# A change to a kernel

A Trainium2 kernel in raw Bass. Each change is traced through the code before it is run; then its result is given, and at the end why.

## The inputs

From the reference program:

~~~python
D_MODEL = 1024
BATCH = 1
SEQ = 256
DEPTH = 1
DEC_BATCH = 8
DEC_SEQ = 8
PAST_LEN = 2048
PAGE_SIZE = 128
SSD_D_INNER = D_MODEL
SSD_HEADDIM = 64
SSD_HEADS = SSD_D_INNER // SSD_HEADDIM
SSD_GROUPS = 2
SSD_STATE = 128
SSD_CONV = 4
SSD_CHUNK = 128
SSD_CONV_DIM = SSD_D_INNER + 2 * SSD_GROUPS * SSD_STATE
S5_WIDTH = D_MODEL
S5_GROUP = 16
S5_GROUPS = S5_WIDTH // S5_GROUP
S5_STATE = 64
IN_PROJ_SPLITS = (
    SSD_D_INNER,
    SSD_D_INNER + SSD_CONV_DIM,
    SSD_D_INNER + SSD_CONV_DIM + SSD_HEADS,
    SSD_D_INNER + SSD_CONV_DIM + SSD_HEADS + S5_WIDTH,
    SSD_D_INNER + SSD_CONV_DIM + SSD_HEADS + S5_WIDTH + D_MODEL,
)
IN_PROJ_DIM = SSD_D_INNER + SSD_CONV_DIM + SSD_HEADS + S5_WIDTH + 2 * D_MODEL
MEM_LEN = 256
MEM_HEADS = 4
MEM_HEAD_DIM = D_MODEL // MEM_HEADS
MOE_GROUPS = 4
MOE_EXPERTS_PER_GROUP = 8
MOE_TOP_K = 2
MOE_D_FF = D_MODEL // 2
NORM_EPS = 1e-6
kernel_name = 'hybrid_ssd_s5_memxattn_hmoe_step'
~~~

The reference program's inputs, by name, type and shape:

~~~text
x_prompt: float32 [1, 256, 1024]
x_sample: float32 [8, 8, 1024]
state_conv: float32 [1, 8, 3, 1536]
state_ssd: float32 [1, 8, 16, 64, 128]
state_s5_re: float32 [1, 8, 64, 64]
state_s5_im: float32 [1, 8, 64, 64]
cache_mem_k: float32 [1, 8, 256, 4, 256]
cache_mem_v: float32 [1, 8, 256, 4, 256]
mem_prompt: float32 [1, 256, 1024]
norm_mix_g: float32 [1, 1024]
w_in: float32 [1, 1024, 5648]
conv_w: float32 [1, 4, 1536]
conv_b: float32 [1, 1536]
ssd_dt_bias: float32 [1, 16]
ssd_a_log: float32 [1, 16]
ssd_d: float32 [1, 16]
ssd_norm_g: float32 [1, 1024]
w_ssd_branch: float32 [1, 1024, 1024]
s5_lambda_re: float32 [1, 64, 64]
s5_lambda_im: float32 [1, 64, 64]
s5_log_step: float32 [1, 64]
s5_b_re: float32 [1, 64, 64, 16]
s5_b_im: float32 [1, 64, 64, 16]
s5_c_re: float32 [1, 64, 16, 64]
s5_c_im: float32 [1, 64, 16, 64]
s5_d: float32 [1, 1024]
w_glu: float32 [1, 1024, 2048]
b_glu: float32 [1, 2048]
w_mix_out: float32 [1, 1024, 1024]
norm_mem_q_g: float32 [1, 1024]
norm_mem_kv_g: float32 [1, 1024]
w_mem_q: float32 [1, 1024, 1024]
w_mem_k: float32 [1, 1024, 1024]
w_mem_v: float32 [1, 1024, 1024]
w_mem_o: float32 [1, 1024, 1024]
norm_ffn_g: float32 [1, 1024]
w_router_group: float32 [1, 1024, 4]
b_router_group: float32 [1, 4]
w_router_expert: float32 [1, 1024, 32]
b_router_expert: float32 [1, 32]
w_exp_gate: float32 [1, 4, 8, 1024, 512]
w_exp_up: float32 [1, 4, 8, 1024, 512]
w_exp_down: float32 [1, 4, 8, 512, 1024]
norm_final_g: float32 [1024]
~~~

## The kernel

This version passes the check below. Parts that the changes do not touch are left out, as marked.

~~~python
from contextlib import ExitStack
import concourse.bass as bass
from concourse import mybir
F32 = mybir.dt.float32
F32R = mybir.dt.float32r
I32 = mybir.dt.int32
ACT = mybir.ActivationFunctionType
ALU = mybir.AluOpType
AX = mybir.AxisListType
P = 128
D = 1024
KT = D // P
NP, NS = 256, 64
T = NP + NS
NB, LS = 8, 8
ROWS = (128, 128, 64)
NC = 3
# ... lines 18 to 22 left out
NST = S5G * S5N // P
# ... lines 24 to 59 left out
def phase_extras(i):
    x = {"U3": [f"W{i}"]}
    if i + 1 < NQ:
        x["U2" if i == 0 else "U1"] = [f"X{i + 1}.0"]
        x.setdefault("U3" if i == 0 else "U2", []).insert(0, f"X{i + 1}.1")
# ... lines 65 to 83 left out
HST = NST // 2
COL = {"z": 0, "xbc": D, "dt": D + CD, "u5": D + CD + HEADS, "ga": D + CD + HEADS + D, "gb": D + CD + HEADS + 2 * D}
V_MIX, V_SSD, V_Q, V_KV, V_FFN, V_D5, V_GLU, V_CW, V_CB = 0, 8, 16, 24, 32, 40, 48, 64, 112
BLOCKS = (
# ... lines 88 to 96 left out
    + [("gv0", "w_glu", 0), ("gg0", "w_glu", D), ("gv1", "w_glu", BLK), ("gg1", "w_glu", D + BLK)]
# ... lines 98 to 105 left out
for _name, _, _ in BLOCKS[SPLIT0:]:
# ... lines 107 to 115 left out
def plan():
    j = ["par"]
    j += [f"x{k}" for k in range(5)] + ["rx", "x5", "u50"]
# ... lines 119 to 138 left out
    for c in range(NC):
        j += [f"tr{c}0", f"tr{c}1", f"tb{c}", f"cb{c}"]
# ... lines 141 to 173 left out
        j += [f"o{u}{c}" for c in range(NC - (u == 3))]
        if u:
            j += [f"ft{2 * u - 2}", f"ft{2 * u - 1}"]
    j += [f"o3{NC - 1}", "ft6", "ft7", "lg", "rk"]
# ... lines 178 to 189 stand in the diff
    "whi wlo hn_hi hn_lo yb_hi yb_lo u5_hi u5_lo mrg_hi mrg_lo q_hi q_lo ao_hi ao_lo diag rsb ssq rsn tn wrg nmax prn nmax_s pexp_s sb_full ob_full osb zeroed lgT rt_lg nm rt_a rt_e rt_m rt_d rt_x window npass "
    "raw_rest unit_done half_done hg rsf fys sil hid sel selw side4 side5 side6 side7 got4 got5 got6 got7 y_a y_b pass_done fy "
        "out_kv out_s5 out_st0 out_st1 out_st2 out_st3 out_hl ss_fin out_y out_y0"
).split()
def layer(nc, a, o):
    ctx = ExitStack()
    with ctx:
        def sb(name, shape, dt=F32):
            return ctx.enter_context(nc.sbuf_tensor(name, shape, dt))
        def sem(name):
            return ctx.enter_context(nc.semaphore(name))
# ... lines 201 to 209 left out
        def w(at, *dims):
            n = 1
            for d in dims:
                n *= d
            v = work[:, at:at + n]
            return view(v, dims)
# ... lines 216 to 227 left out
        ident = sb("ident", [P, P])
        ones = sb("ones", [P, P])
        upto = sb("upto", [P, P])
        before = sb("before", [P, P])
        upto_s = sb("upto_s", [NS, NB, LS])
        same_s = sb("same_s", [NS, NB, LS])
        iota = sb("iota", [P, P + 1])
        half2 = sb("half2", [P, 2])
# ... lines 236 to 247 left out
        lpow = of_early(2, Q + 1, NST)
        slp = of_early(2, NST)
        vec = sb("vec", [P, 124])
        lam = of_early(104)
        hglu = sb("hglu", [P, KT])
        e = sb("e", [P, 8, 2, NST])
        s5p = sb("s5p", [P, 16, NST])
# ... lines 255 to 261 left out
        ss = sb("ss", [P, 5])
# ... lines 263 to 273 left out
        psum = [ctx.enter_context(nc.psum_tensor(f"bank{i}", [P, 512], F32)) for i in range(8)]
# ... lines 275 to 279 left out
        def bank(job):
            return psum[BANK[job][0]]
        def got(eng, job):
            b, turn = BANK[job]
            eng.wait_ge(full[b], turn + 1)
        def done(eng, job):
            b, turn = BANK[job]
            eng.wait_ge(free[b], turn + 1)
        def emptied(ins, job):
            ins.then_inc(free[BANK[job][0]], 1)
# ... lines 290 to 297 left out
        xt = r(0, NC, D)
        hnT = w(0, KT, T)
        u5T = w(2560, Q, KT, NCK)
        kT = w(5120, KT, MEM)
        vm = w(7168, 2, D)
        xn = [w(5120, D), w(6144, D)]
# ... lines 304 to 310 stand in the diff
        lsrow = w(12928, 2)
        dd8 = w(12930, 2)
        xcT = w(9216, CT, T)
        mnT = w(13056, KT, MEM)
# ... lines 315 to 319 left out
        sin = view(ring[:, 21504:24064], (2, NST, NCK))
        memraw = view(ring[:, 21504:23552], (2, D))
        yT = [view(ring[:, 21504 + 1024 * i:22528 + 1024 * i], (Q, 4, 2, S5K)) for i in range(2)]
        sls = view(ring[:, 24064:24576], (2, NB * NST))
        kbd = [view(ring[:, 17408:21504], (4, Q, P)), w(13056, 4, Q, P)]
        bx = w(15104, 2, NST, 2, S5K)
        btmp = w(15104, HST, Q, S5K)
        cn = w(17152, 2, NST, S5K)
        ug = w(18176, 8, KT * NCK)
        bnat = w(20736, 2, NST, S5K)
        bb = w(21760, 2, NST, S5K)
        hprev = w(20736, 2, NST, NCK)
        h0s = w(23296, 2, NB, NST)
        rot = w(9216, 2, NST, PCK)
        rottmp = w(11264, 2, NST, 16)
        rm = w(12032, NST, PCK)
        slt = w(11520, NB, NST)
# ... lines 337 to 342 left out
        kout = w(13056, 2, D)
        s5out = w(15104, 6, P)
        ncout = w(16128, CD)
        xdt = r(0, NC, D)
        wx = r(3072, NC, D)
# ... lines 348 to 350 left out
        s0T = r(11264, D)
        hl = r(8192, D)
# ... lines 353 to 371 left out
        h = w(20736, NC, D)
# ... lines 373 to 385 left out
        kv = [view(slots[5], (2, 2, D)), view(ring[:, 8192:12288], (2, 2, D)), w(9216, 2, 2, D)]
# ... lines 387 to 396 left out
        xs = [w(3072 + D * i, KT, EX, ES) for i in range(2)]
# ... lines 398 to 402 left out
        hsq = w(3072, D)
        hhT = w(7168, 4, EX, ES)
        ysb = w(7680, D)
# ... lines 406 to 418 left out
        fy = [w(1024 * i, D) for i in range(NC)]
# ... lines 420 to 426 left out
        def read_passes(eng, reg):
            eng.wait_ge(s["npass"], 1)
            eng.reg_load(reg, np_i[0:1, 0:1])
        def by_chunk(v):
# ... lines 431 to 438 stand in the diff
            sp.dma_start(dd8[0:KT], a["ssd_d"][0].rearrange("(s h) -> s h", h=2)).then_inc(s["ld_par"], 16)
            def load_block(n):
                name, weight, c0 = BLOCKS[n]
                m = n - STAT_SLOTS
# ... lines 443 to 462 left out
            sp.dma_start(memraw, a["mem_prompt"][0].rearrange("(c p) d -> p c d", p=P)).then_inc(s["ld_mem"], 16)
            for ri, name in enumerate(("s5_b_re", "s5_b_im")):
                small(bnat[:, ri], a[name][0].rearrange("(s h) n k -> (h n) s k", h=2), "ld_b")
            load_block(1)
            for ri, name in enumerate(("state_s5_re", "state_s5_im")):
                small(st_nat[:, ri], a[name][0].rearrange("(r b) (s h) n -> (b s) r (h n)", r=2, h=2), "ld_s5")
            small(cv_nat[0:3 * NB], a["state_conv"][0].rearrange("b t n -> (b t) n"), "ld_s5")
            for ri, name in enumerate(("s5_c_re", "s5_c_im")):
                for h_ in range(2):
                    small(cnat[:, ri, :, h_], a[name][0].rearrange("(t i) k n -> (i k) t n", i=8), "ld_s5")
            load_block(BIDX["mk0"])
            sp.wait_ge(s["consts"], 1)
            small(wdt[:, :, 0:HEADS], a["w_in"][0][:, COL["dt"]:COL["dt"] + HEADS].rearrange("(k p) n -> p k n", p=P), "ld_small")
            small(wr[:, :, 0:NG], a["w_router_group"][0].rearrange("(k p) n -> p k n", p=P), "ld_small")
            small(wr[:, :, NG:], a["w_router_expert"][0].rearrange("(k p) n -> p k n", p=P), "ld_small")
            small(dtb[:, :], a["ssd_dt_bias"].to_broadcast([P, HEADS]), "ld_small")
            small(alog[:, :], a["ssd_a_log"].to_broadcast([P, HEADS]), "ld_small")
            small(rbias[:, 0:NG], a["b_router_group"].to_broadcast([P, NG]), "ld_small")
            small(rbias[:, NG:], a["b_router_expert"].to_broadcast([P, NG * NE]), "ld_small")
            small(g2[:, :], a["norm_ffn_g"][0].rearrange("(p k) -> p k", p=P), "ld_small")
# ... lines 483 to 502 left out
            for n in range(BIDX["ga1"], len(BLOCKS)):
                load_block(n)
                if BLOCKS[n][0] == "mx0":
                    sp.wait_ge(s["glu_used"], 4)
                    sp.dma_start(h[:, 0:2, :], a["x_prompt"][0].rearrange("(c p) d -> p c d", p=P)).then_inc(s["ld_h"], 16)
                    sp.dma_start(h[0:NS, 2, :], a["x_sample"].rearrange("b l d -> (b l) d")).then_inc(s["ld_h"], 16)
# ... lines 509 to 516 left out
            sp.dma_start(gfin[0], g_final[:, 0:BLK].to_broadcast([P, BLK])).then_inc(s["ld_fin"], 16)
            sp.dma_start(gfin[1], g_final[:, BLK:D].to_broadcast([P, BLK])).then_inc(s["ld_fin"], 16)
# ... lines 519 to 578 left out
        def _(pool):
            n = [0]
            def q(ins):
                n[0] += 1
                ins.then_inc(s["pool"], 1)
                pool.wait_ge(s["pool"], n[0])
# ... lines 585 to 598 stand in the diff
            keep(upto_s[:, :, :], [[-LS, NB], [0, LS]], 0, 1, 0.0)
            keep(same_s[:, :, :], [[-LS, NB], [0, LS]], 0, 1, 0.0)
# ... lines 601 to 606 stand in the diff
            q(pool.tensor_tensor(fold2[:, :], ident[:, 0:NG + NG * NE], ident[:, 64:64 + NG + NG * NE], ALU.add))
            pool.memset(wdt.rearrange("p k n -> p (k n)"), 0.0)
# ... lines 609 to 615 stand in the diff
            for k in range(1, 5):
                m = 2 ** k
                new, old = rot[:, :, :, m:2 * m], rot[:, :, :, 0:m]
                er = e[:, 3 + k, 0].unsqueeze(1).unsqueeze(3).to_broadcast([P, 2, NST, m])
                ei = e[:, 3 + k, 1].unsqueeze(1).unsqueeze(3).to_broadcast([P, 2, NST, m])
# ... lines 621 to 624 left out
            q(pool.tensor_copy(rm, s5p[:, 0].unsqueeze(2).to_broadcast([P, NST, PCK])))
            pool.memset(rm[:, :, 0:1], 0.0).then_inc(s["rtab"], 1)
            done(pool, "par")
            pool.wait_ge(s["ld_small"], 16 * 8)
            pool.tensor_tensor(wr[:, :, :], wr[:, :, :], vec[:, V_FFN:V_FFN + KT].unsqueeze(2).to_broadcast([P, KT, NG + NG * NE]),
# ... lines 630 to 632 left out
            l8 = [lpow[:, ri, 0].unsqueeze(1).to_broadcast([P, NB, NST]) for ri in range(2)]
# ... lines 634 to 648 left out
            for ri, part in enumerate(("re", "im")):
                pool.dma_start(o[part + "p"].rearrange("l b (s h) n -> (l b s) (h n)", h=2),
                               s5out[0:NST, ri]).then_inc(s["out_s5"], 16)
# ... lines 652 to 668 left out
        def _(act):
            n = [0]
            def q(ins):
                n[0] += 1
                ins.then_inc(s["act"], 1)
                act.wait_ge(s["act"], n[0])
            def rows(dst, src, sem_):
                act.dma_start(dst, src).then_inc(s[sem_], 16)
            for at, name in ((V_MIX, "norm_mix_g"), (V_SSD, "ssd_norm_g"), (V_Q, "norm_mem_q_g"), (V_KV, "norm_mem_kv_g"),
                             (V_FFN, "norm_ffn_g"), (V_D5, "s5_d"), (V_GLU, "b_glu")):
                k = a[name].shape[1] // P
                rows(vecrow[at:at + k], a[name][0].rearrange("(k p) -> k p", p=P), "ld_vec")
            rows(vecrow[V_CW:V_CB], a["conv_w"][0].rearrange("t (k p) -> (t k) p", p=P), "ld_vec")
            rows(vecrow[V_CB:124], a["conv_b"][0].rearrange("(k p) -> k p", p=P), "ld_vec")
            def sqrt_table():
                q(act.activation(tab[:, :], ones[:, 0:1], ACT.Sqrt))
# ... lines 685 to 695 stand in the diff
            act.activation(s5p[:, 0], lam[:, 2 * NST:3 * NST], ACT.Exp).then_inc(s["s5c"], 1)
            got(act, "rx")
            emptied(act.activation(rsb, bank("rx")[:, 0:T], ACT.Copy), "rx")
            act.wait_ge(s["s5w"], 2)
            act.activation(s5p[:, 3], s5p[:, 1], ACT.Exp).then_inc(s["s5c"], 1)
            act.activation(s5p[:, 0], s5p[:, 1], ACT.Exp, scale=float(Q))
            act.wait_ge(s["s5w"], 3)
            act.activation(e[:, 0, 1], s5p[:, 6], ACT.Sin)
            act.activation(e[:, 0, 0], s5p[:, 7], ACT.Sin).then_inc(s["s5c"], 1)
# ... lines 705 to 711 stand in the diff
                got(act, f"u5{m}")
                emptied(act.activation(u5T[:, :, m], by_chunk(bank(f"u5{m}")[:, 0:T]), ACT.Copy), f"u5{m}")
            got(act, "s5h")
            emptied(act.activation(h0s.rearrange("p r b s -> p (r b s)"), bank("s5h")[:, 0:512], ACT.Copy), "s5h")
# ... lines 716 to 768 left out
            for m in range(CT):
# ... lines 770 to 778 left out
                if m == 8:
                    act.wait_ge(s["ld_small"], 16 * 8)
# ... lines 781 to 812 left out
            emptied(act.activation(s5out[0:NST, 0:2].rearrange("p a n -> p (a n)"), bank("s5o0")[0:NST, 0:256], ACT.Copy), "s5o0")
# ... lines 814 to 829 left out
            for c in range(NC):
                R = ROWS[c]
                got(act, f"tb{c}")
                emptied(act.activation(btok[0:R, c].rearrange("p g n -> p (g n)"), bank(f"tb{c}")[0:R, 0:256], ACT.Copy), f"tb{c}")
            def decay(t):
                for hd in (2 * t, 2 * t + 1):
# ... lines 836 to 839 left out
                    for c in range(NC):
                        cols = slice(P * c, P * c + ROWS[c])
# ... lines 842 to 846 left out
            def rest_z(m):
                act.wait_ge(s["zf"], m - 2)
                act.activation(zT[:, m], psum[6 + (m - 3) % 2][:, 0:T], ACT.Copy).then_inc(s["ze"], 1)
# ... lines 850 to 889 left out
            for m in range(KT):
                act.wait_ge(s["y_done"], m + 1)
                act.activation(ysq[:, m], y[:, m], ACT.Square).then_inc(s["ysq"], 1)
# ... lines 893 to 947 left out
            def unit_squares(job, n0, i, c):
                R = ROWS[c]
                done(act, f"{job}{i}{c}")
                act.activation(usq[job][0:R], h[0:R, c, 256 * i:256 * (i + 1)], ACT.Square, accum_out=ssp[0:R, c, i:i + 1]).then_inc(
                    s["ssq"], 1)
                act.wait_ge(s["ssq"], n0 + NC * i + c + 1)
            def rows_hi(k):
                got(act, f"fq{k}")
                act.activation(q_hi[:, k], bank(f"fq{k}")[:, 0:T], ACT.Copy, scale=vec[:, V_Q + k:V_Q + k + 1]).then_inc(
# ... lines 957 to 988 left out
            def exps(k):
                act.wait_ge(s["nmax"], k + 1)
                emptied(act.activation(pr[k % 2], bank(f"sc{k}")[:, 0:MEM], ACT.Exp, bias=att[:, k % 2, 0:1],
                                       accum_out=att[:, k % 2, 1:2]), f"sc{k}")
            def sample_exps(b):
                act.wait_ge(s["nmax_s"], b + 1)
                act.activation(spr[b % 2], psum[6][:, 0:MEM], ACT.Exp, bias=satt[:, b % 2, 0:1],
                               accum_out=satt[:, b % 2, 1:2]).then_inc(s["pexp_s"], 1)
# ... lines 997 to 1031 left out
            sqrt_table()
# ... lines 1033 to 1039 left out
            act.activation(lgT[0:64 + NG + NG * NE], psum[6][0:64 + NG + NG * NE, 0:T], ACT.Copy).then_inc(s["rt_lg"], 1)
            act.wait_ge(s["rsn"], 1)
            for c in range(NC):
                R = ROWS[c]
# ... lines 1044 to 1050 left out
            with act.Fori(0, npass) as rr:
                def side(item):
                    b, n_ = USE[item]
                    act.wait_ge(s[f"side{b}"], rr * USES[b] + (n_ + 1))
                    return psum[b]
# ... lines 1056 to 1059 left out
                def experts_in(i):
                    r_ = 0 if i else 1
                    b = side(f"X{i}.{r_}")
# ... lines 1063 to 1065 left out
                    taken(ins, f"X{i}.{r_}")
                def gated(i):
# ... lines 1068 to 1070 left out
                    act.activation(gs, psum[0][:, :], ACT.Silu).then_inc(s["sil"], 1)
# ... lines 1072 to 1079 left out
                def outputs(i):
# ... lines 1081 to 1083 left out
                    act.activation(ysb[:, 0:BLK], psum[2][:, :], ACT.Copy).then_inc(s["y_a"], 1)
# ... lines 1085 to 1097 left out
                act.activation(tab[:, :], ones[:, 0:1], ACT.Sqrt)
                for n_, (i, c) in enumerate([(i, c) for i in range(2) for c in range(NC)]):
                    R = ROWS[c]
                    side_ = USE[f"S{NQ - 1}.{2 * c + i}"]
                    act.wait_ge(s[f"got{side_[0]}"], rr * USES[side_[0]] + (side_[1] + 1))
                    act.activation(hsq[0:R, 0:BLK], h[0:R, c, BLK * i:BLK * (i + 1)], ACT.Square,
                                   accum_out=ssp[0:R, c, i:i + 1]).then_inc(s["ss_fin"], 1)
# ... lines 1105 to 1109 left out
            for i in range(2):
                ins = act.activation(fy[NC - 1][0:NS, BLK * i:BLK * (i + 1)], hg[i][0:NS], ACT.Copy, scale=rs[0:NS, NC - 1:NC])
            ins.then_inc(s["fys"], 1)
            act.wait_ge(s["fys"], 1)
            act.dma_start(o["ys"].rearrange("b l d -> (b l) d"), fy[NC - 1][0:NS]).then_inc(s["out_y"], 16)
            act.wait_ge(s["fy"], 4)
            act.dma_start(o["yp"][0, P:NP, BLK:D], fy[1][:, BLK:D]).then_inc(s["out_y"], 16)
        @block.tensor
        def _(pe):
            at = [0]
            def take(job):
                assert PLAN[at[0]] == job, (PLAN[at[0]], job)
                at[0] += 1
                b, turn = BANK[job]
                if turn:
                    pe.wait_ge(free[b], turn)
                return psum[b]
            def end(ins, job):
                ins.then_inc(full[BANK[job][0]], 1)
            def tr(out, in_, rows=P):
                return nc.tensor.transpose(out, in_, ident[0:rows, 0:rows])
# ... lines 1131 to 1142 left out
                end(ins, job)
            def proj_tok(job, block_, src, c, R):
                b = take(job)
                wv = blk(block_)
                for k in range(KT):
# ... lines 1148 to 1178 stand in the diff
                    b = take(f"m{c}{hf}")
                    for j in range(4):
                        ins = tr(b[:, P * j:P * (j + 1)], xn[c][:, P * (4 * hf + j):P * (4 * hf + j + 1)])
                    end(ins, f"m{c}{hf}")
            b = take("u50")
# ... lines 1184 to 1196 left out
            pe.wait_ge(s["ld_s5"], 16 * 7)
            b = take("s5h")
            for ri in range(2):
                for k in range(2):
                    ins = tr(b[:, 256 * ri + P * k:256 * ri + P * (k + 1)], st_nat[:, ri, k])
            end(ins, "s5h")
            b = take("cvs")
            for k in range(CT):
                ins = tr(b[:, 24 * k:24 * k + 24], cv_nat[0:24, P * k:P * (k + 1)], 24)
            end(ins, "cvs")
            for i in range(4):
                b = take(f"ct{i}")
                for k in range(2):
                    for ri in range(2):
                        ins = tr(b[:, P * (2 * k + ri):P * (2 * k + ri + 1)],
# ... lines 1212 to 1230 left out
            for job in STAGE:
# ... lines 1232 to 1238 left out
                elif kind == "bt":
                    b = take(job)
                    pe.wait_ge(s["btab"], m // 8 + 1)
                    for k in range(2):
                        for ri in range(2):
                            st = 2 * m + k
                            ins = tr(b[:, P * (2 * k + ri):P * (2 * k + ri + 1)],
# ... lines 1246 to 1249 left out
            up = [upto[:, :], upto[:, :], upto_s[:, :, :].rearrange("p b l -> p (b l)")]
            al = [ones[:, :], ones[:, :], same_s[:, :, :].rearrange("p b l -> p (b l)")]
            for m in range(CT):
                proj("xbc", m, hnT, T)
                if m == 5:
                    b = take("dtT")
                    pe.wait_ge(s["ld_small"], 16 * 8)
# ... lines 1257 to 1260 left out
                if m == 7:
                    b = take("dt3")
                    done(pe, "dtT")
                    for c in range(NC):
                        R = ROWS[c]
                        ins = nc.tensor.matmul(b[0:R, HEADS * c:HEADS * (c + 1)], dtS[:, P * c:P * c + R], fold4[:, :], start=True, stop=True)
                    end(ins, "dt3")
                if m == 9:
                    b = take("cs")
                    pe.wait_ge(s["dt_ready"], 1)
                    for c in range(NC):
                        R = ROWS[c]
# ... lines 1273 to 1299 left out
            def chunk_sum(ft):
# ... lines 1301 to 1310 left out
                for i in range(Q):
                    ins = tr(b[:, NCK * i:NCK * (i + 1)], yT[ft % 2][0:NCK, Q - 1 - i].rearrange("p s h k -> p (s h k)"), NCK)
# ... lines 1313 to 1322 left out
            for m in range(2):
                for hf in range(2):
                    b = take(f"ko{m}{hf}")
                    for j in range(4):
                        ins = tr(b[:, P * j:P * (j + 1)], kT[:, 4 * hf + j, P * m:P * (m + 1)])
# ... lines 1328 to 1330 left out
            for ri in range(2):
                ins = tr(b[0:NST, P * ri:P * (ri + 1)], slp[:, ri])
# ... lines 1333 to 1335 left out
            for ri in range(2):
                for k in range(2):
                    ins = tr(b[:, P * (2 * ri + k):P * (2 * ri + k + 1)], sls[:, ri, P * k:P * (k + 1)])
# ... lines 1339 to 1341 left out
            for i in range(3):
                b = take(f"nc{i}")
                for j in range(4):
                    ins = tr(b[0:27, P * j:P * (j + 1)], last3[:, 4 * i + j])
# ... lines 1346 to 1348 left out
            for c in range(NC):
                R, c0 = ROWS[c], HEADS * (NC + c - 1)
# ... lines 1351 to 1357 left out
            for k in range(2):
                for i in range(4):
                    rows, hd = slice(32 * i, 32 * i + 32), 32 * i + 16 + 2 * (2 * i + k)
# ... lines 1361 to 1673 left out
            for c in range(NC):
                R = ROWS[c]
# ... lines 1676 to 1679 left out
            def busy(n=1):
                for _ in range(n):
                    nc.tensor.matmul(psum[7][:, :], ones[:, :], h[:, 0, 0:BLK], start=True, stop=True)
# ... lines 1683 to 1685 left out
            nc.tensor.matmul(b[:, 0:NC * nx], before[:, :], moh[:, :, NG:], start=True, stop=False)
            for c in range(NC - 1):
                ins = nc.tensor.matmul(b[:, nx * (c + 1):NC * nx], ones[:, :],
                                       moh[:, c:c + 1, NG:].to_broadcast([P, NC - 1 - c, nx]), start=False, stop=(c == NC - 2))
            end(ins, "rk")
            for c in range(NC):
                R = ROWS[c]
                ins = nc.tensor.matmul(psum[7][:, 0:nx], ones[0:R, :], moh[0:R, c, NG:], start=(c == 0), stop=(c == NC - 1))
# ... lines 1694 to 1699 left out
            with pe.Fori(0, npass) as rr:
                def side(item):
# ... lines 1702 to 1704 left out
                    return psum[b]
# ... lines 1706 to 1716 left out
                def gate_up(i, j):
                    part, half = divmod(j, 2)
                    if j < 2:
                        evacuated(f"X{i}.{j}")
# ... lines 1721 to 1723 left out
                    for k in range(4):
                        kk = 4 * half + k
                        for x in range(EX):
                            ins = nc.tensor.matmul(psum[part][ES * x:ES * (x + 1), :], xs[i % 2][:, kk, x], wt[x][:, k],
                                                   start=(kk == 0), stop=(kk == KT - 1))
                    ins.then_inc(s["unit_done"], 1)
                def down(i, half):
# ... lines 1731 to 1737 left out
                    def product(k, n_):
                        j = 2 * half + k
                        for x in range(EX):
                            ins = nc.tensor.matmul(psum[2 + n_][ES * x:ES * (x + 1), :], hhT[:, j, x],
# ... lines 1742 to 1758 left out
                def filler():
                    nc.tensor.matmul(psum[6][:, :], ones[:, :], tn[:, 0].rearrange("p k t -> p (k t)")[:, 0:BLK], start=True, stop=True)
                def experts_in(i, r_):
                    b = side(f"X{i}.{r_}")
# ... lines 1763 to 1765 left out
                    for j in range(4):
                        if i == 0 and r_ == 0 and j == 2:
                            filler()
                        for c in range(NC):
                            R = ROWS[c]
# ... lines 1771 to 1773 left out
                    full_(ins, f"X{i}.{r_}")
                def weights_in(i):
                    b = side(f"W{i}")
                    pe.wait_ge(s["selw"], rr * NQ + (i + 1))
                    for c in range(NC):
                        R = ROWS[c]
                        ins = tr(b[:, P * c:P * c + R], selw[0:R, c].rearrange("p x n -> p (x n)"), R)
                    full_(ins, f"W{i}")
                def turn(i):
                    b = side(f"T{i}")
                    pe.wait_ge(s["hid"], rr * NQ + (i + 1))
                    for j in range(4):
                        ins = tr(b[:, P * j:P * (j + 1)], hh[:, j])
                    full_(ins, f"T{i}")
                def scatter(i, k):
# ... lines 1789 to 1793 left out
                    full_(nc.tensor.matmul(b[0:ROWS[c], :], wT[i % 2][:, P * c:P * c + ROWS[c]],
                                           ysb[:, BLK * half:BLK * (half + 1)], start=True, stop=True), f"S{i}.{k}")
                def side_work(item):
                    kind, (a_, *b_) = item[0], [int(v) for v in item[1:].split(".")]
                    {"X": experts_in, "W": weights_in, "T": turn, "S": scatter}[kind](a_, *b_)
# ... lines 1799 to 1816 left out
        def _(dve):
            n = [0]
            def q(ins):
                n[0] += 1
                ins.then_inc(s["dve"], 1)
                dve.wait_ge(s["dve"], n[0])
            TT, TS, STT = dve.tensor_tensor, dve.tensor_scalar, dve.scalar_tensor_tensor
            def root(use, cols=slice(0, NC)):
                TS(var[:, cols], ss[:, cols], 1.0 / D, EPS, ALU.mult, ALU.add).then_inc(s["var"], 1)
# ... lines 1826 to 1828 left out
            def newton(cols, name=None):
                q(dve.reciprocal(rs0[:, cols], rs0[:, cols]))
                q(TT(rs1[:, cols], rs0[:, cols], rs0[:, cols], ALU.mult))
                q(STT(out=rs1[:, cols], in0=rs1[:, cols], scalar=-0.5, in1=var[:, cols], op0=ALU.mult, op1=ALU.mult))
                ins = STT(out=rs[:, cols], in0=rs1[:, cols], scalar=1.5, in1=rs0[:, cols], op0=ALU.add, op1=ALU.mult)
                if name:
                    ins.then_inc(s[name], 1)
# ... lines 1836 to 1862 stand in the diff
            q(TT(xi, li, step, ALU.mult))
            TT(xr, lr, step, ALU.mult).then_inc(s["s5w"], 1)
            magic = 12582912.0
            q(TS(k_, xi, 1.0 / TWO_PI, magic, ALU.mult, ALU.add))
            q(TS(k_, k_, magic, None, ALU.subtract))
            q(STT(out=red, in0=k_, scalar=-6.28125, in1=xi, op0=ALU.mult, op1=ALU.add))
            q(STT(out=red, in0=k_, scalar=-(TWO_PI - 6.28125), in1=red, op0=ALU.mult, op1=ALU.add))
            q(TS(red, red, PI, -PI, ALU.min, ALU.max))
            q(TS(redc, red, TWO_PI / 4, None, ALU.add))
            q(TS(t0, redc, PI, -TWO_PI, ALU.is_gt, ALU.mult))
            q(TT(redc, redc, t0, ALU.add))
            TS(redc, redc, PI, -PI, ALU.min, ALU.max).then_inc(s["s5w"], 1)
            done(dve, "rx")
            for k in (0, 1, 2, 3, 4, 6, 7, 5):
                src = bank(f"x{k}") if k < 6 else psum[k]
                if k == 5:
                    got(dve, "x5")
                ins = STT(out=hnT[:, k], in0=src[:, 0:T], scalar=vec[:, V_MIX + k:V_MIX + k + 1], in1=rsb,
# ... lines 1881 to 1885 left out
            def scaled(c):
                TS(xn[c], memraw[:, c], rs[:, NC + c:NC + c + 1], None, ALU.mult).then_inc(s["xn"], 1)
            def turned(kind, c, R, dst, v0):
                for hf in range(2):
                    job = f"{kind}{c}{hf}"
                    got(dve, job)
                    emptied(TT(dst[:, 4 * hf:4 * hf + 4, P * c:P * c + R],
                               bank(job)[:, :].rearrange("p (k l) -> p k l", k=4)[:, :, 0:R],
                               vec[:, v0 + 4 * hf:v0 + 4 * hf + 4].unsqueeze(2).to_broadcast([P, 4, R]), ALU.mult), job)
# ... lines 1895 to 1912 left out
            q(TS(t0, lbr, 1.0, None, ALU.subtract))
            q(TT(t1, t0, lr, ALU.mult))
            q(TT(t2, lbi, li, ALU.mult))
            q(TT(t1, t1, t2, ALU.add))
            q(TT(cr, t1, den, ALU.mult))
            q(TT(t1, lbi, lr, ALU.mult))
# ... lines 1919 to 1925 stand in the diff
            dve.wait_ge(s["ld_b"], 32)
            crb, cib = (v.unsqueeze(2).to_broadcast([P, NST, S5K]) for v in (cr, ci))
            tm, tm2 = w(15104, NST, S5K), w(15616, NST, S5K)
            TT(bb[:, 0], bnat[:, 0], crb, ALU.mult)
# ... lines 1930 to 1934 left out
            ptmp = w(15104, 2, 4, NST)
# ... lines 1936 to 1939 left out
            for m in (1, 2, 4):
                new, old = lpow[:, :, Q - 2 * m:Q - m], lpow[:, :, Q - m:Q]
                pr_, pi_ = (lpow[:, ri, Q - m].unsqueeze(1).unsqueeze(2).to_broadcast([P, 2, m, NST]) for ri in range(2))
# ... lines 1943 to 1960 left out
            def conv(m):
# ... lines 1962 to 1968 left out
                q(TS(vo, vi[:, 0:344], vec[:, V_CW + m:V_CW + m + 1], vec[:, V_CB + m:V_CB + m + 1], ALU.mult, ALU.add))
                for k in range(1, 4):
                    q(STT(out=vo, in0=vi[:, k:k + 344], scalar=vec[:, V_CW + CT * k + m:V_CW + CT * k + m + 1], in1=vo,
# ... lines 1972 to 1978 left out
            for ri in range(2):
                for h_ in range(2):
                    TS(bx[:, ri, :, h_], bb[:, ri], half2[:, h_:h_ + 1], None, ALU.mult).then_inc(s["bmat"], 1)
# ... lines 1982 to 2024 left out
            for m in range(CT):
                conv(m)
                if m == 7:
                    got(dve, "dt3")
                    dve.wait_ge(s["ld_small"], 16 * 8)
                    TT(dtx[:, 0:2], bank("dt3")[:, 0:32].rearrange("p (c n) -> p c n", c=2),
                       dtb[:, :].unsqueeze(1).to_broadcast([P, 2, HEADS]), ALU.add)
                    emptied(TT(dtx[0:NS, 2], bank("dt3")[0:NS, 32:48], dtb[0:NS, :], ALU.add), "dt3")
                    done(dve, "dt3")
                    q(TS(dtm, dtx, -1.0, None, ALU.mult))
                    TT(dte, dtx, dtm, ALU.min).then_inc(s["dtx"], 1)
                if m == 8:
                    dve.wait_ge(s["dtx"], 1)
                    q(TS(dtm, dtx, 0.0, None, ALU.max))
# ... lines 2039 to 2042 left out
                if m == 10:
                    got(dve, "cs")
                    for dst, c0 in ((csk, 0), (tot, 48)):
                        dve.tensor_copy(dst[:, 0:2], bank("cs")[:, c0:c0 + 32].rearrange("p (c n) -> p c n", c=2))
                        ins = dve.tensor_copy(dst[0:NS, 2], bank("cs")[0:NS, c0 + 32:c0 + 48])
# ... lines 2048 to 2050 left out
            def block_taps(ft):
# ... lines 2052 to 2065 left out
                STT(out=own, in0=ident[:, :], scalar=vec[:, V_D5 + ft:V_D5 + ft + 1], in1=own, op0=ALU.mult, op1=ALU.add)\
# ... lines 2067 to 2080 left out
            for c in range(NC):
                R = ROWS[c]
                for i in range(2):
                    job = f"tr{c}{i}"
# ... lines 2085 to 2093 left out
                emptied(TT(cbT[0:R, :, P * c:P * c + R], bank(job)[0:R, 0:2 * P].rearrange("p (g l) -> p g l", g=2)[:, :, 0:R],
                           (upto[:, :], upto[:, :], upto_s[:, :, :].rearrange("p b l -> p (b l)"))[c].unsqueeze(1).to_broadcast(
                               [R, 2, R]), ALU.mult), job)
            done(dve, "tb2")
            for g in range(2):
                ins = TT(bblk[0:NS, g], btok[0:NS, 2, g].unsqueeze(1).to_broadcast([NS, NB, P]),
# ... lines 2100 to 2107 left out
            def masked(t):
                for hd in (2 * t, 2 * t + 1):
# ... lines 2110 to 2112 left out
                    TT(v[0:NS, NP:T], v[0:NS, NP:T], cbT[0:NS, g, NP:T], ALU.mult).then_inc(s["mt"], 1)
# ... lines 2114 to 2200 left out
            dve.wait_ge(s["ld_h"], 32)
# ... lines 2202 to 2226 left out
            TS(var[:, 0:NC], ss[:, 0:NC], 1.0 / D, EPS, ALU.mult, ALU.add).then_inc(s["var"], 1)
# ... lines 2228 to 2236 left out
            dve.memset(psum[7][:, :], 0.0).then_inc(s["zeroed"], 1)
# ... lines 2238 to 2253 left out
            def minus_max(v, src, name):
                q(dve.reduce_max(v[:, 3:4], src[:, 0:MEM], AX.X))
                TS(v[:, 0:1], v[:, 3:4], -1.0, None, ALU.mult).then_inc(s[name], 1)
            def normalized(k):
# ... lines 2258 to 2260 left out
                TS(pr[k % 2], pr[k % 2], v[:, 2:3], None, ALU.mult).then_inc(s["prn"], 1)
# ... lines 2262 to 2278 left out
            for k in range(NB):
# ... lines 2280 to 2292 left out
                TS(oS, psum[7][:, 0:MD], v[:, 2:3], None, ALU.mult).then_inc(s["osb"], 1)
# ... lines 2294 to 2318 left out
            TS(var[:, 0:NC], ss[:, 0:NC], 1.0 / D, EPS, ALU.mult, ALU.add).then_inc(s["var"], 1)
# ... lines 2320 to 2334 left out
            def wide(v, k):
                return v.to_broadcast([P, NC, k])
# ... lines 2337 to 2346 left out
            TT(rt[:, 1, :, 0:NG], lgG, wide(top(0), NG), ALU.subtract).then_inc(s["rt_a"], 1)
# ... lines 2348 to 2378 left out
            TS(np_i[:, :], rt[:, 21, 0, 0:1], 1.0, None, ALU.add).then_inc(s["npass"], 1)
            npass = passes(dve)
            with dve.Fori(0, npass) as rr:
# ... lines 2382 to 2400 left out
                def next_window():
                    TS(ranks[:, :], ranks[:, :], float(ES), None, ALU.add).then_inc(s["window"], 1)
# ... lines 2403 to 2417 left out
                def outputs(i):
# ... lines 2419 to 2421 left out
                    dve.tensor_copy(ysb[:, BLK:D], psum[3][:, :]).then_inc(s["y_b"], 1)
# ... lines 2423 to 2428 left out
                def weighted(half):
                    b, n_ = USE[f"S{NQ - 1}.{2 * NC - 2 + half}"]
                    dve.wait_ge(s[f"got{b}"], rr * USES[b] + (n_ + 1))
                    TT(hg[half][0:NS], h[0:NS, NC - 1, BLK * half:BLK * (half + 1)], gfin[half][0:NS], ALU.mult).then_inc(s["hg"], 1)
                dve.wait_ge(s["pass_done"], rr + 1)
                dve.wait_ge(s["ld_fin"], 32)
# ... lines 2435 to 2471 left out
                STT(out=var[:, 0:NC], in0=ssp[:, :, 1], scalar=1.0 / D, in1=var[:, 0:NC], op0=ALU.mult, op1=ALU.add).then_inc(s["var"], 1)
# ... lines 2473 to 2509 left out
~~~

## The check

Each version is built for the chip and then run in the instruction-level simulator with its race detector on. The run must end, and the outputs must be finite and agree with the reference within bounds. A version can fail by a data race, a semaphore race, a deadlock, NaN or inf, wrong values, a read of memory that it has not written, or a refusal by the build. The simulator fills memory that was never written with NaN and refuses most reads of bytes that still belong to an earlier tile.

## Change 1, to the kernel above

~~~diff
--- before.py
+++ after.py
@@ -178,12 +178,13 @@
     return j
 PLAN = plan()
 RB = 6
+WARM = 8
 BANK = {job: (n % RB, n // RB) for n, job in enumerate(PLAN)}
 assert len(BANK) == len(PLAN)
 LAST = {f"{kind}{i}": f"{kind}{4 * i + 3}" for kind, n in (("u5", 2), ("xbc", 3), ("mk", 2)) for i in range(n)}
 LAST.update({f"mv{i}": f"mv{2 * i + 1}" for i in range(2)})
 SEMS = (
-    "ld_vec ld_par ld_x ld_mem ld_small ld_s5 ld_b ld_st0 ld_st1 ld_st2 ld_st3 ld_k0 ld_k1 ld_k2 ld_v0 ld_v1 ld_v2 ld_h ld_fin "
+    "ld_vec ld_par ld_x0 ld_x1 ld_x2 ones_ok ident_ok ld_mem ld_small ld_s5 ld_b ld_st0 ld_st1 ld_st2 ld_st3 ld_k0 ld_k1 ld_k2 ld_v0 ld_v1 ld_v2 ld_h ld_fin "
     "dve act pool consts rows ss var rs0 xn s5w s5c s5par bmat btab rtab rot hprev sls ctab kbd xc convout "
     "u5_out u5_in "
     "zs dtx sp_e dt_ready cs_in wdec etot bblk zf ze csm mt y_done ysq yr yn glu_used "
@@ -304,7 +305,6 @@
         st_nat = w(7168, 2, 2, P)
         cv_nat = w(7680, CD)
         junk = w(11264, D)
-        junk2 = w(9216, D)
         lamrow = w(12288, 3, P)
         vecrow = w(12672, P)
         ddrow = w(12800, P)
@@ -431,8 +431,9 @@
             return v.rearrange("p (c j) -> p j c", j=Q)
         @block.sync
         def _(sp):
-            sp.dma_start(xt[:, 0:2, :], a["x_prompt"][0].rearrange("(c p) d -> p c d", p=P)).then_inc(s["ld_x"], 16)
-            sp.dma_start(xt[0:NS, 2, :], a["x_sample"].rearrange("b l d -> (b l) d")).then_inc(s["ld_x"], 16)
+            for c in range(2):
+                sp.dma_start(xt[:, c], a["x_prompt"][0, P * c:P * (c + 1)]).then_inc(s[f"ld_x{c}"], 16)
+            sp.dma_start(xt[0:NS, 2, :], a["x_sample"].rearrange("b l d -> (b l) d")).then_inc(s["ld_x2"], 16)
             sp.dma_start(lamrow[0:NST, 0], a["s5_lambda_re"][0].rearrange("(s h) n -> s (h n)", h=2)).then_inc(s["ld_par"], 16)
             sp.dma_start(lamrow[0:NST, 1], a["s5_lambda_im"][0].rearrange("(s h) n -> s (h n)", h=2)).then_inc(s["ld_par"], 16)
             sp.dma_start(lsrow[0:NST], a["s5_log_step"][0].rearrange("(s h) -> s h", h=2)).then_inc(s["ld_par"], 16)
@@ -585,14 +586,17 @@
             def keep(v, pattern, base, cm, fill, op=ALU.is_ge):
                 q(pool.affine_select(out=v, in_=v, compare_op=op, fill=fill, base=base, pattern=pattern,
                                      channel_multiplier=cm))
-            for v, c in ((ident, 0.0), (ones, 1.0), (upto, 1.0), (before, 1.0), (half2, 0.0)):
+            pool.memset(ones[:, :], 1.0).then_inc(s["ones_ok"], 1)
+            q(pool.memset(ident[:, :], 0.0))
+            pool.affine_select(out=ident[:, :], in_=ident[:, :], compare_op=ALU.not_equal, fill=1.0, base=0, pattern=[[-1, P]],
+                               channel_multiplier=1).then_inc(s["ident_ok"], 1)
+            for v, c in ((upto, 1.0), (before, 1.0), (half2, 0.0)):
                 pool.memset(v[:, :], c)
             for v, c in ((upto_s, 1.0), (same_s, 1.0), (sel16, 1.0), (dsm, 0.0)):
                 pool.memset(v.rearrange("p a b -> p (a b)") if len(v.shape) == 3 else v[:, :, :, :], c)
             pool.memset(ss[:, :], 1.0)
             pool.memset(ssp.rearrange("p c u -> p (c u)"), 1.0)
             q(pool.iota(iota[:, :], pattern=[[1, P + 1]], base=0, channel_multiplier=0, allow_small_or_imprecise_dtypes=True))
-            keep(ident[:, :], [[-1, P]], 0, 1, 1.0, ALU.not_equal)
             keep(upto[:, :], [[1, P]], 0, -1, 0.0)
             keep(before[:, :], [[1, P]], -1, -1, 0.0)
             keep(upto_s[:, :, :], [[LS, NB], [1, LS]], 0, -1, 0.0)
@@ -601,6 +605,7 @@
             keep(same_s[:, :, :], [[LS, NB], [0, LS]], LS - 1, -1, 0.0)
             keep(sel16[:, :, :], [[-32, 4], [-16, 2]], 0, 1, 0.0)
             keep(sel16[:, :, :], [[32, 4], [16, 2]], 15, -1, 0.0)
+            pool.wait_ge(s["ident_ok"], 1)
             q(pool.tensor_copy(fold4[:, :], ident[:, 0:HEADS]))
             for i in range(1, 4):
                 q(pool.tensor_tensor(fold4[:, :], fold4[:, :], ident[:, 32 * i:32 * i + HEADS], ALU.add))
@@ -609,7 +614,7 @@
             q(pool.memset(half2[0:64, 0:1], 1.0))
             pool.memset(half2[64:128, 1:2], 1.0).then_inc(s["consts"], 1)
             pool.wait_ge(s["s5par"], 1)
-            pool.wait_ge(s["ss"], 4)
+            pool.wait_ge(s["ss"], 5)
             pool.memset(rot[:, 0, :, 0:1], 1.0)
             q(pool.memset(rot[:, 1, :, 0:1], 0.0))
             q(pool.tensor_copy(rot[:, :, :, 1], e[:, 3]))
@@ -685,11 +690,13 @@
             def root(use, cols=slice(0, NC)):
                 act.wait_ge(s["var"], use + 1)
                 act.activation(rs0[:, cols], var[:, cols], ACT.Sqrt).then_inc(s["rs0"], 1)
+            act.wait_ge(s["ones_ok"], 1)
+            sqrt_table()
             act.wait_ge(s["consts"], 1)
-            sqrt_table()
-            act.wait_ge(s["ld_x"], 32)
-            for c in range(2):
-                act.activation(junk, xt[:, c], ACT.Square, accum_out=ss[:, c:c + 1]).then_inc(s["ss"], 1)
+            for c in range(NC):
+                R = ROWS[c]
+                act.wait_ge(s[f"ld_x{c}"], 16)
+                act.activation(junk[0:R], xt[0:R, c], ACT.Square, accum_out=ss[0:R, c:c + 1]).then_inc(s["ss"], 1)
                 act.wait_ge(s["ss"], c + 1)
             root(0)
             act.wait_ge(s["s5w"], 1)
@@ -705,7 +712,7 @@
             act.wait_ge(s["ld_mem"], 16)
             for c in range(2):
                 act.activation(junk, memraw[:, c], ACT.Square, accum_out=ss[:, 3 + c:4 + c]).then_inc(s["ss"], 1)
-                act.wait_ge(s["ss"], 3 + c)
+                act.wait_ge(s["ss"], NC + 1 + c)
             sqrt_table()
             root(1, slice(NC, NC + 2))
             for m in range(KT):
@@ -1148,31 +1155,43 @@
                     ins = nc.tensor.matmul(b[0:R, :], src[:, k, P * c:P * c + R], wv[:, k, :],
                                            start=(k == 0), stop=(k == KT - 1))
                 end(ins, job)
+            pe.wait_ge(s["ones_ok"], 1)
+            def wide(v, n):
+                for _ in range(n):
+                    nc.tensor.matmul(v, ones[:, :], ones[:, :], start=True, stop=True)
+            wide(psum[7][:, 0:P], WARM)
+            par = take("par")
+            xb = [take(f"x{k}") for k in range(5)]
+            pe.wait_ge(s["ident_ok"], 1)
+            def rows_of_x(b, k, c):
+                return tr(b[:, P * c:P * c + ROWS[c]], xt[0:ROWS[c], c, P * k:P * (k + 1)], ROWS[c])
+            for c in range(NC):
+                pe.wait_ge(s[f"ld_x{c}"], 16)
+                for k in range(5):
+                    ins = rows_of_x(xb[k], k, c)
+                    if c == NC - 1:
+                        end(ins, f"x{k}")
+                for k in (6, 7):
+                    rows_of_x(psum[k], k, c)
+            wide(psum[7][:, 384:512], 4)
+            pe.wait_ge(s["ld_vec"], 16 * 9)
+            tr(par[:, 0:124], vecrow[0:124], 124)
+            pe.wait_ge(s["rows"], 1)
+            for i in range(3):
+                tr(par[:, 124 + NST * i:124 + NST * (i + 1)], lamrow[0:NST, i], NST)
+            end(tr(par[:, 220:228], ddrow[0:KT], KT), "par")
             pe.wait_ge(s["consts"], 1)
-            par = take("par")
-            def rows_of_x(b, k):
-                for c in range(NC):
-                    ins = tr(b[:, P * c:P * c + ROWS[c]], xt[0:ROWS[c], c, P * k:P * (k + 1)], ROWS[c])
-                return ins
-            pe.wait_ge(s["ld_x"], 32)
-            for k in range(5):
-                end(rows_of_x(take(f"x{k}"), k), f"x{k}")
-                if k == 2:
-                    pe.wait_ge(s["ld_vec"], 16 * 9)
-                    tr(par[:, 0:124], vecrow[0:124], 124)
-                    pe.wait_ge(s["rows"], 1)
-                    for i in range(3):
-                        tr(par[:, 124 + NST * i:124 + NST * (i + 1)], lamrow[0:NST, i], NST)
-                    end(tr(par[:, 220:228], ddrow[0:KT], KT), "par")
-            for k in (6, 7):
-                rows_of_x(psum[k], k)
+            wide(psum[7][:, 384:512], 6)
             b = take("rx")
             pe.wait_ge(s["diag"], 1)
             for c in range(NC):
                 R = ROWS[c]
                 ins = nc.tensor.matmul(b[:, P * c:P * c + R], ones[0:R, :], diag[0:R, c, 0:R], start=True, stop=True)
             end(ins, "rx")
-            end(rows_of_x(take("x5"), 5), "x5")
+            b = take("x5")
+            for c in range(NC):
+                ins = rows_of_x(b, 5, c)
+            end(ins, "x5")
             def memory_in(c):
                 pe.wait_ge(s["xn"], c + 3)
                 for hf in range(2):
@@ -1836,27 +1855,24 @@
                     dve.wait_ge(s[name], 1)
                 else:
                     q(ins)
-            dve.wait_ge(s["consts"], 1)
             dve.wait_ge(s["ld_par"], 16 * 4)
             dve.tensor_copy(lamrow[0:NST, 2].rearrange("p (h n) -> p h n", h=2), lsrow[0:NST].unsqueeze(2).to_broadcast([NST, 2, 64]))
             dve.tensor_copy(ddrow[0:KT].rearrange("p (h n) -> p h n", h=2),
                             dd8[0:KT].unsqueeze(2).to_broadcast([KT, 2, 64])).then_inc(s["rows"], 1)
-            dve.wait_ge(s["ld_x"], 32)
-            q(TT(junk2[0:NS], xt[0:NS, 2], xt[0:NS, 2], ALU.mult))
-            q(dve.tensor_reduce(ss[0:NS, 2:3], junk2[0:NS], AX.X, ALU.add))
-            dve.wait_ge(s["ss"], 2)
+            dve.wait_ge(s["consts"], 1)
+            dve.wait_ge(s["ss"], NC)
             TS(var[:, 0:NC], ss[:, 0:NC], 1.0 / D, EPS, ALU.mult, ALU.add).then_inc(s["var"], 1)
-            got(dve, "par")
-            dve.tensor_copy(lam[:, :], bank("par")[:, 124:228])
-            emptied(dve.tensor_copy(vec[:, :], bank("par")[:, 0:124]), "par")
-            done(dve, "par")
-            TS(hglu[:, :], vec[:, V_GLU + KT:V_GLU + 2 * KT], 0.5, None, ALU.mult).then_inc(s["s5w"], 1)
             dve.wait_ge(s["var"], 1)
             dve.wait_ge(s["rs0"], 1)
             newton(slice(0, NC))
             for c in range(NC):
                 ins = TS(diag[:, c], ident[:, :], rs[:, c:c + 1], None, ALU.mult)
             ins.then_inc(s["diag"], 1)
+            got(dve, "par")
+            dve.tensor_copy(lam[:, :], bank("par")[:, 124:228])
+            emptied(dve.tensor_copy(vec[:, :], bank("par")[:, 0:124]), "par")
+            done(dve, "par")
+            TS(hglu[:, :], vec[:, V_GLU + KT:V_GLU + 2 * KT], 0.5, None, ALU.mult).then_inc(s["s5w"], 1)
             (step, xr, xi, mag, k_, t0, red, redc, lbr, lbi, cr, ci, den, t1, t2, t3) = (s5p[:, i] for i in range(16))
             lr, li = lam[:, 0:NST], lam[:, NST:2 * NST]
             dve.wait_ge(s["s5c"], 1)
@@ -1919,7 +1935,7 @@
             q(TT(t2, t0, li, ALU.mult))
             q(TT(t1, t1, t2, ALU.subtract))
             q(TT(ci, t1, den, ALU.mult))
-            dve.wait_ge(s["ss"], 4)
+            dve.wait_ge(s["ss"], NC + 2)
             root(1, slice(NC, NC + 2))
             for c in range(2):
                 scaled(c)
~~~

### Trace

1. The hunks in the diff's order:
   - `WARM = 8` is added. Semaphore `ld_x` becomes `ld_x0 ld_x1 ld_x2`, and `ones_ok` and `ident_ok` are new.
   - `junk2 = w(9216, D)` is removed.
   - SP: one x load of two chunks becomes two loads, each chunk with its own semaphore.
   - Pool: `ones` and `ident` are made first with their own semaphores, `ident_ok` is waited before `fold4`, and the `ss` wait goes from 4 to 5.
   - ACT: the sqrt table waits on `ones_ok` only. All three x chunks are squared on ACT. The memory-row waits become 4 and 5.
   - PE: warm-up matmuls go to bank 7. `par` and x0 to x4 are taken together, transposes run chunk by chunk, and `par` is filled later. Two more `wide` calls write bank 7 columns 384:512.
   - DVE: the square of chunk 2 is dropped, `consts` is waited later, and the norm root and `diag` move ahead of emptying `par`. The later `ss` wait is NC + 2.

2. SP loads. `xt` is `r(0, NC, D)`, so `xt[:, c]` is [128, 1024], and `a["x_prompt"][0, P * c:P * (c + 1)]` is rows 0..127 or 128..255 by 1024. The shapes agree. Each semaphore receives one DMA of 16, and every printed reader waits 16. No count mixes two DMAs in flight, so this is tighter than the old shared 32.

3. Pool start. `pool.memset(ones[:, :], 1.0).then_inc(s["ones_ok"], 1)` has one increment. `q(pool.memset(ident[:, :], 0.0))` makes `pool` 1 and waits for 1, so the in-place select reads a finished zero fill. The select increments `ident_ok`, not `pool`, so n stays consistent with the semaphore. Could `fold4` read `ident` before the select lands? `pool.wait_ge(s["ident_ok"], 1)` stands directly before that copy. `fold2` and the final `consts` increment come later on the same queue, so `consts` still covers `ident` and `ones` for every later reader. The old `keep(ident...)` is gone, so the diagonal is filled once.

4. `ss` contents. Pool fills the whole of `ss` with 1.0 before `consts`. Can ACT's `accum_out` land before that fill? ACT now takes `sqrt_table()` after `ones_ok`, but still waits `consts` before the square loop. Rows 64..127 of column 2 keep 1.0, and DVE reads them in `ss[:, 0:NC]` after its own `consts` wait. There is no NaN.

5. `ss` counts. c = 0, 1, 2 increment to 1, 2, 3 with waits 1, 2, 3. The memory rows increment to 4 and 5 with waits `NC + 1 + c` = 4, 5. DVE waits NC = 3, then NC + 2 = 5. Pool waits 5. Only ACT increments in the printed lines, so each threshold means one thing. The reuse of `junk` between squares is held by these same waits. `junk[0:64]` for c = 2 matches `xt[0:64, 2]`.

6. Work-area overlaps. `junk` is 11264..12287, and `rottmp` starts at 11264 with `rm` at 12032. Can Pool write them under an ACT square? Pool waits `ss` 5, which is the last printed write to `junk`. Leaving this at 4 would have exposed the last square. `rm` also covers `lamrow` and `vecrow`, which PE reads for `par`. Pool waits `s5par`, a signal named for the S5 parameters that come after DVE's `done(dve, "par")`; its increment is left out. The removed `junk2` frees words at 9216, which `rot` uses, so one hazard is gone.

7. ACT and DVE around the root. ACT `root(0)` waits `var` 1. DVE issues `var` after `ss` 3. DVE waits `rs0` 1, runs newton, then writes `diag` from `ident` after `consts`. None of this needs `par`, so moving `par` behind it creates no backward wait on this side.

8. PE plan order. PLAN begins par, x0..x4, rx, x5, u50. With RB = 6, par is bank 0 turn 0, x0..x4 are banks 1..5 turn 0, rx is bank 0 turn 1, and x5 is bank 1 turn 1. The code takes par, x0..x4, rx, x5, so `assert PLAN[at[0]] == job` holds. The first six takes do not wait.

9. Is there a cycle at rx? `take("rx")` waits `free[0]` 1, which is DVE emptying par. DVE gets there after `diag`, which needs ACT squares, `consts` and `ld_x`, none from PE. DVE's `got(dve, "par")` needs PE's `end(... "par")`, which sits before `take("rx")` and needs `ld_vec` 144, `ident_ok` and `rows`. `rows` is issued by DVE before any wait on PE. ACT issues 7 + 2 = 9 `ld_vec` loads ahead of its waits. The chain runs forward. x5 needs `free[1]` 1: DVE's loop handles k = 0 before `got(dve, "x5")` at the end. That closes too.

10. Transpose trips. c = 0 writes columns 0:128 of banks 1..5, 6 and 7, c = 1 writes 128:256, and c = 2 writes 256:320 from 64 rows. x0..x4 are signalled at c = 2 only. Banks 6 and 7 carry no signal of their own; DVE reads them after `done(dve, "rx")`. PE reaches rx later and matmuls complete in program order, as the Trainium skill's TensorE page says, so those reads are ordered.

11. Bank 7 warm-up. `wide(psum[7][:, 0:P], WARM)` leaves 128.0 in columns 0:128 with the written bits set. Does the k = 7 transpose add to it? The same helper writes x5 into bank 1 columns 0:320 after x0 was transposed into exactly those columns, and x5 reaches `hnT` correctly only if a transpose overwrites. So the 128.0 is replaced. The later `wide` calls hit 384:512, beyond T = 320. Their `start=True` clears bits over the bank but not data, as the PSUM page of the Trainium skill states, and nothing accumulates in bank 7 then.

12. Bank conflict on 7? DVE first reads `psum[7]` after rx is emptied by ACT. All 8 + 4 + 6 wide matmuls precede rx on PE. No other engine's printed access to bank 7 falls in that window. The `wide` operands are `ones`, covered by `ones_ok`.

13. `par` contents. PE transposes `vecrow` after `ld_vec`, and `lamrow` and `ddrow` after `rows`. `rows` follows `ld_par` 64, and rows 0, 1 of `lamrow` come from those same loads. DVE's two copies need no constant, so delaying its `consts` wait is harmless. Columns 0:124, 124:220, 220:228 are filled, and DVE reads 0:124 and 124:228.

14. `s5w`. DVE still increments it first with `hglu`, after `done(dve, "par")`, and ACT waits 1 before reading `lam`. The order and count are unchanged. `rsb` on ACT follows that Exp, which needs DVE past `par`; DVE then blocks on `s5c` 1, which the Exp supplies before ACT's `got(act, "rx")`. This is not circular.

15. Left-out lines: the reuse of the `xt` ring area is in the omitted lines. The reader set shrank by the DVE square, while ACT's third read ends before `diag`, hence before rx and x5, just as the DVE read did. Any guard on the x5 transposes covers it. Four more semaphores are added; the visible names number about 133.

16. Weighing: no printed line gives a fault. The riskiest new access is the warm-up write to bank 7 columns that the x transposes then fill. PE order and the overwriting transpose close it. Next is `junk` against `rottmp`, closed by `pool.wait_ge(s["ss"], 5)`. The remaining risk is in omitted users of `ss` or the `xt` slots. The forecast is a pass.

Verdict before the run: it passes the check (chance of passing: 88 in 100).

### Result

The version passed the check. It also gave the right result on a Trainium2 chip.

## Why change 1 passed

A near version failed with a data race:

~~~text
PsumBankConflict: PSUM bank conflict (core 0): DVE READ(bank0) and the earlier PE WRITE(bank0) both use PSUM bank 0, partitions 0-31, and nothing orders them: the earlier instruction is PE instruction #43 and engine DVE is only synchronized with PE instructions through #38.
Prior Instruction I-1995 :  PE Matmult out=[dt.float32@bank0_set+256:[[512, 128], [1, 128]]] in=[dt.float32@ones_set:[[128, 128], [1, 128]], dt.float32@ones_set:[[128, 128], [1, 128]]] start_tensor_calc=True stop_tensor_calc=True tile_size=(128, 128) tile_position=(0, 0) 
[cut]
~~~

From that version to this one:

~~~diff
--- before.py
+++ after.py
@@ -1174,5 +1174,5 @@
                 for k in (6, 7):
                     rows_of_x(psum[k], k, c)
-            wide(par[:, 256:256 + P], 4)
+            wide(psum[7][:, 384:512], 4)
             pe.wait_ge(s["ld_vec"], 16 * 9)
             tr(par[:, 0:124], vecrow[0:124], 124)
@@ -1182,5 +1182,5 @@
             end(tr(par[:, 220:228], ddrow[0:KT], KT), "par")
             pe.wait_ge(s["consts"], 1)
-            wide(par[:, 256:256 + P], 5)
+            wide(psum[7][:, 384:512], 6)
             b = take("rx")
             pe.wait_ge(s["diag"], 1)
@@ -1189,5 +1189,4 @@
                 ins = nc.tensor.matmul(b[:, P * c:P * c + R], ones[0:R, :], diag[0:R, c, 0:R], start=True, stop=True)
             end(ins, "rx")
-            wide(b[:, 384:512], 5)
             b = take("x5")
             for c in range(NC):
~~~

The fragile place is the set of filler matmuls around `end(tr(par[:, 220:228], ddrow[0:KT], KT), "par")`. That increment lets DVE run `got(dve, "par")` and read bank 0. In the near version `wide(par[:, 256:256 + P], 5)` followed it, so PE kept writing bank 0 unordered with that read. The message fits: DVE is synchronized through PE #38, the conflicting write is #43, five instructions later, at `bank0_set+256` with `ones` as both operands. The columns are disjoint, but the rule, given in the message and on the skill's PSUM page, counts bank and quadrant, not address.

Here the later fillers are `wide(psum[7][:, 384:512], 6)`. DVE reads `psum[7]` only after `done(dve, "rx")`. That needs ACT to empty rx, which needs `end(ins, "rx")`, later on PE than all 8 + 4 + 6 = 18 fillers. Matmuls complete in program order, so the reads are ordered. Columns 384:512 also lie beyond T = 320.

The near version's `wide(b[:, 384:512], 5)` after `end(ins, "rx")` had the same shape against ACT's read of bank 0. It is likely a second conflict, not run separately, and is gone here. Its four fillers ahead of par's signal were ordered by it.

The trace in hindsight. The forecast was right. Step 12 decided it: it asks for bank 7's first reader and places all 18 fillers before rx; step 10 supplies the order within PE. Step 11 takes the transpose's overwrite from x5 reusing bank 1, an inference from working code; the correct outputs support it. Step 6 rested on the unseen increment of `s5par`, and step 15 on the omitted reuse of the `xt` ring area. The pass settles both for the checker, and the chip run gave the right result. The trace did not say that fillers issued after a bank's `end` must avoid that bank until PE has waited for its reader to be done, which is what the near version broke.

To carry over. When filler matmuls are added to keep PE busy, check for each one whether its bank has already been signalled full to a DVE or ACT reader; disjoint columns in the same bank and quadrant do not help.
